# A change to a kernel

A Trainium2 kernel in raw Bass. Each change is traced through the code before it is run; then its result is given, and at the end why.

## The inputs

From the reference program:

~~~python
D_MODEL = 1024
BATCH = 1
SEQ = 256
DEPTH = 2
GRID_W = 64
N_HEADS = 16
N_KV_HEADS = 4
HEAD_DIM = D_MODEL // N_HEADS
GROUP = N_HEADS // N_KV_HEADS
Q_BLOCK = 128
ROPE_THETA = 10000.0
ATTN_QKV = N_HEADS * HEAD_DIM + 2 * N_KV_HEADS * HEAD_DIM
GLA_HEADS = 4
GLA_DK = D_MODEL // 2 // GLA_HEADS
GLA_DV = D_MODEL // GLA_HEADS
GLA_QK = GLA_HEADS * GLA_DK
GLA_V = GLA_HEADS * GLA_DV
GATE_RANK = 16
GATE_TAU = 16.0
GLA_CHUNK = 64
GLA_IN = 2 * GLA_QK + 2 * GLA_V + 2 * GATE_RANK
D_FF = 4 * D_MODEL
N_MIXERS = 2
N_ATTN = (DEPTH + 1) // 2
N_GLA = DEPTH // 2
EPS = 1e-6
N_ATTN_HEADS = 8
ATTN_HEAD_DIM = 64
ATTN_WIDTH = N_ATTN_HEADS * ATTN_HEAD_DIM
MOBA_BLOCK = 256
MOBA_TOPK = 3
Q_CHUNK = 16
CONV_WIDTH = 512
CONV_K = 3
N_BRANCH = 2
SPLIT_SIZES = (ATTN_WIDTH, ATTN_WIDTH, ATTN_WIDTH, CONV_WIDTH, CONV_WIDTH, CONV_WIDTH, D_MODEL, D_MODEL)
IN_COLS = sum(SPLIT_SIZES)
SPLIT_POINTS = tuple(int(s) for s in np.cumsum(SPLIT_SIZES)[:-1])
PEER_HEADS = 8
def setup_inputs(seed=0):
    out = dict(first_inputs(seed))
    for name, value in second_inputs(seed + 1).items():
        if name != "x":
            out[name + "_2"] = value
    return out
def setup_inputs(seed=0):
    import zlib
    import numpy as np
    out = dict(_drawn_inputs(seed))
    spreads = {}
    factors = {'attn_q_norm': 3.731, 'attn_k_norm': 3.43, 'norm2_g_2': 2.878, 'final_g_2': 2.91}
    for name, (base, spread) in spreads.items():
        noise = np.random.default_rng([zlib.crc32(name.encode()), seed]).standard_normal(out[name].shape)
        drawn = base * np.exp(spread * noise) if base else spread * noise
        out[name] = __import__('jax').numpy.asarray(drawn.astype(out[name].dtype))
    for name, factor in factors.items():
        out[name] = (out[name] * factor).astype(out[name].dtype)
    return out
~~~

## The kernel

This version passes the check below. Parts that the changes do not touch are left out, as marked.

~~~python
import math
from contextlib import ExitStack, contextmanager
import numpy as np
import concourse.bass as bass
from concourse import mybir
ALU = mybir.AluOpType
ACT = mybir.ActivationFunctionType
AX = mybir.AxisListType
F32 = mybir.dt.float32
F32R = mybir.dt.float32r
U32 = mybir.dt.uint32
P = 128
D = 1024
S = 256
T = S // P
KC = D // P
HALF = 512
# ... lines 18 to 27 left out
LAYERS = 2
# ... lines 29 to 31 left out
PH, NKEYS, DKEY, TOPK = 8, 128, 128, 16
# ... lines 33 to 37 left out
SHIFT1, SCALE1, GATE1, SHIFT2, SCALE2, GATE2 = range(6)
class Chain:
    def __init__(self, eng, sem):
        self.eng, self.sem, self.n = eng, sem, 0
# ... lines 42 to 47 left out
        for ins in many:
# ... lines 49 to 52 left out
        for ins in many:
# ... lines 54 to 65 left out
class Stage:
    def __init__(self, nc, K, mem, name):
        K.stages += 1
        self.nc, self.K, self.mem, self.name, self.used = nc, K, mem, f"{name}{K.stages}", 0
    def sb(self, name, shape, dt=F32):
        return self.mem.enter_context(self.nc.sbuf_tensor(f"{self.name}_{name}", shape, dt))
# ... lines 72 to 76 left out
    def pool_sem(self, name):
        self.K.pool_sems += 1
        return self.mem.enter_context(self.nc.semaphore(f"{self.name}_{name}",
# ... lines 80 to 85 left out
        st = Stage(nc, K, mem, name)
# ... lines 87 to 90 left out
def ring_view(K, slot, k=KC):
    return K.ring[:, slot, :].rearrange("p (k n) -> p k n", k=k)
def begin_ring(nc, K):
    K.loaded = K.used = 0
    nc.all_engine_barrier(sems_to_clear=range(K.ring_in[0].num, K.ada_out.num + 1))
def start_panels(dma, K, panels, split_done=None, first=None):
    for src, k in panels:
        before = K.loaded - SLOTS
# ... lines 99 to 105 left out
    first = K.used
# ... lines 107 to 122 left out
        loaded, made, gpsimd_own = map(st.sem, ("loaded", "made", "gpsimd_own"))
# ... lines 124 to 139 left out
def row_of(K, layer, n):
    return K.ada_dram[layer, n:n + 1, :].partition_broadcast(P)
def halves(a, n):
    t, h = n // 2, n % 2
    return a[:, 4 * h:4 * h + 4, t * P:(t + 1) * P]
def norm(nc, K, gain=None, hT=None, out=None, panels=(), there=None):
    with stage(nc, K, "norm") as st:
        xn = st.sb("xn", [P, T, D])
        plain = gain is not None or there is not None
        rows = st.sb("rows", [P, D]) if gain is not None else there if there is not None else K.mod[:, 0, :]
        ssq, ms, std, rstd = (st.sb(n, [P, T]) for n in ("ssq", "ms", "std", "rstd"))
        tp = st.ps("tp", [P, 2 * T, HALF])
        squares = tp[:].rearrange("p (t b) n -> p t (b n)", t=T)
        squared, ms_done, std_done, scaled, xn_done, turned, hi_done, loaded, stored, dve_own = map(
            st.sem, ("squared", "ms_done", "std_done", "scaled", "xn_done", "turned", "hi_done", "loaded",
                     "stored", "dve_own"))
# ... lines 156 to 214 left out
        xn = st.sb("xn", [P, T, D])
        ssq, ms, std, rstd = (st.sb(n, [P, 2, T]) for n in ("ssq", "ms", "std", "rstd"))
        tp = st.ps("tp", [P, 2 * T, HALF])
        squares = tp[:].rearrange("p (t b) n -> p t (b n)", t=T)
        (squared, ms_done, std_done, x_done, scaled, xn_done, turned, hi_done, dve_own) = map(
            st.sem, ("squared", "ms_done", "std_done", "x_done", "scaled", "xn_done", "turned", "hi_done", "dve_own"))
# ... lines 221 to 289 left out
def mlp(nc, K, hT, w_in, w_out, conditions, following=(), rows=(), scale=None):
    PAIRS = D_FF // HALF
# ... lines 292 to 294 left out
    panels = take_panels(K, 2 * PAIRS)
# ... lines 296 to 298 left out
    K.loaded = panels[0] + 2 * PAIRS
    layer, c, rows_ada, bias = conditions
    ROWS = ADA // P
# ... lines 302 to 479 left out
        self.K, self.sums, self.bank, self.xn, self.squares, self.rows, self.hT = K, sums, bank, xn, squares, rows, hT
        self.ssq = st.sb("tail_ssq", [P, T, 2])
        self.ms, self.std, self.rstd = (st.sb(f"tail_{n}", [P, T]) for n in ("ms", "std", "rstd"))
# ... lines 483 to 506 left out
    def transposes(self, pe, t):
        for h in range(2):
            pe.wait_ge(self.xn_done, 2 * t + h + 1)
            for k in range(4):
                f = (4 * h + k) * P
                mm = pe.transpose(self.bank(2 * t + h)[:, k * P:(k + 1) * P], self.xn[:, t, f:f + P], self.K.ident[:])
            mm.then_inc(self.turned, 1)
# ... lines 514 to 574 left out
def gla(nc, K, A, memory, csum, gain, own_panels, out_panels, following):
# ... lines 576 to 580 left out
    hT, shared, keysT = memory.hT, memory.shared, memory.keysT
    panels = take_panels(K, PANELS + 2)
    z0 = 2 * GLA_H * GLA_DK + 2 * GLA_H * GLA_DV
    steps = [(r, t) for r in range(2) for t in range(T)]
    order = ((0, 1, 2), (3, 2, 1))
    with stage(nc, K, "gla") as st:
# ... lines 587 to 593 left out
        ssq, ms, std, rstd = (st.sb(n, [P, GLA_H, T]) for n in ("ssq", "ms", "std", "rstd"))
# ... lines 595 to 599 left out
        with ExitStack() as early:
            def first(name, shape):
                return early.enter_context(nc.sbuf_tensor(f"{st.name}_{name}", shape, F32))
# ... lines 603 to 608 left out
        def flat(a):
            return a[:].rearrange("p a n -> p (a n)")
# ... lines 611 to 722 left out
                def transposes(m, n):
                    u = (n, 4 + n)[m == 0]
                    if m == 1:
                        pe.wait_ge(ke_done, n + 1)
                        pe.wait_ge(exped, 13 if n >= 2 else 10)
                    else:
                        pe.wait_ge(qe_done, n + 1)
                        pe.wait_ge(moved, n + 1)
                    for h in range(GLA_H):
                        mm = pe.transpose(turn(n)[:, h * P:(h + 1) * P], grown(n)[m][:, h * P:(h + 1) * P], K.ident[:])
                    mm.then_inc(turned, 1)
# ... lines 734 to 994 left out
                def normalise(half):
                    for t in range(T):
                        for h in (2 * half, 2 * half + 1):
                            ins = dve.scalar_tensor_tensor(out=o[:, t, h, :], in0=o[:, t, h, :],
                                                           scalar=rstd[:, h, t:t + 1],
                                                           in1=gate[:, t, h * GLA_DV:(h + 1) * GLA_DV], op0=ALU.mult,
                                                           op1=ALU.mult)
                        ins.then_inc(ready, 1)
# ... lines 1003 to 1042 left out
    PAIRS = N_HEADS // 2
    GROUPS = ((0, 8), (1, N_KV), (0, 8))
    hT, shared, keysT = memory.hT, memory.shared, memory.keysT
    panels = take_panels(K, PANELS + 2)
    scale = HD ** -0.5
# ... lines 1048 to 1059 left out
        ms, std, rstd = (st.sb(n, [P, 3, T, 8]) for n in ("ms", "std", "rstd"))
# ... lines 1061 to 1063 left out
        def flat(a):
            return a[:].rearrange("p a n -> p (a n)")
# ... lines 1066 to 1073 left out
        (scored, shift_done, exp_done, normed, turned, moved, pv_done, o_hi, o_moved, dve_own) = map(
            st.sem, ("scored", "shift_done", "exp_done", "normed", "turned", "moved", "pv_done", "o_hi", "o_moved",
                     "dve_own"))
# ... lines 1077 to 1144 left out
                def transposes(pair):
                    pe.wait_ge(normed, pair + 1)
                    if pair == 0:
                        pe.wait_ge(moved_in, 2 * T)
                    else:
                        pe.wait_ge(moved, pair)
                    for h in (2 * pair, 2 * pair + 1):
                        for t in range(T):
                            for k in range(T):
                                mm = pe.transpose(turn(h)[:, k, t * P:(t + 1) * P],
                                                  probs[:, h % 4, t, k * P:(k + 1) * P], K.ident[:])
                    mm.then_inc(turned, 1)
# ... lines 1157 to 1361 left out
                def normalise(pair):
                    dve.wait_ge(exp_done, 4 * (pair + 1))
                    c = slice(4 * pair, 4 * pair + 4)
                    own(dve.reciprocal(inverse[:, c], total[:, c]))
                    a = probs[:, slots_of(pair), :, :].rearrange("p h t n -> p (h t) n")
                    dve.tensor_tensor(a, a, inverse[:, c].unsqueeze(2).to_broadcast([P, 4, S]),
                                      ALU.mult).then_inc(normed, 1)
# ... lines 1369 to 1398 left out
def block_one(nc, K, A, memory):
# ... lines 1400 to 1415 left out
    norm(nc, K, gain(0, 0), hT=hT, panels=wide(w_qkv, (0, 2)))
    attention(nc, K, A, memory, gain(1, 0), own_panels=wide(w_qkv, (1,)),
              out_panels=wide(w_o, range(2)), following=pairs(0, range(2)))
    mlp(nc, K, hT, A.mlp_w_in[0], A.mlp_w_out[0], conditions(0), following=wide(w_gla, (1, 0, 2, 3)),
        rows=[(memory.shared[:, 0, :], gain(0, 1).partition_broadcast(P))])
    norm(nc, K, hT=hT, there=memory.shared[:, 0, :])
    with nc.sbuf_tensor("csum0", [P, ADA], F32) as csum:
        gla(nc, K, A, memory, csum, gain(1, 1), own_panels=wide(w_gla, (4, 5)),
            out_panels=wide(A.gla_w_o[0], range(2)), following=pairs(1, range(2)))
    mlp(nc, K, hT, A.mlp_w_in[1], A.mlp_w_out[1], conditions(1), following=wide(A.w_in_2[0], range(SLOTS)),
        rows=[(memory.shared[:, 0, :], A.final_norm.rearrange("(a n) -> a n", a=1).partition_broadcast(P)),
              (memory.shared[:, 1, :], row_of(K, 0, SCALE1)),
              (K.mod[:, 0, :], A.norm1_g_2[0:1, :].partition_broadcast(P)),
              (K.mod[:, 1, :], row_of(K, 0, SHIFT1))],
        scale=memory.shared[:, 1, :])
# ... lines 1431 to 1433 left out
        self.K = K
# ... lines 1435 to 1438 left out
        own = Chain(pool, self.own_sem)
# ... lines 1440 to 1448 left out
def mix(nc, K, A, l, hT, shared, keysT, own_panels, following):
    kinds = ["q", "k", "v", "b", "c", "h", 0, 1, 2, 3]
    PANELS = len(kinds)
    panels = take_panels(K, PANELS + 2)
    FIRST, EVERY = 9, 3
    BUFFERS = 4
    scale = HD ** -0.5
    sub_keys = A.keys_turned[l]
    with stage(nc, K, "mix") as st:
        turned = {n: st.sb(n, [P, 4, S]) for n in ("q", "k", "b", "c", "h")}
# ... lines 1459 to 1473 left out
        turn, o = rest[:, 0, 0:3 * P], rest[:, 1, 0:S]
# ... lines 1475 to 1481 left out
            st.sem, ("scored", "bias_done", "shift_done", "exp_done", "normed", "turned_probs", "moved", "pv_done",
                     "o_hi", "o_moved", "merged", "gated", "back", "dve_own"))
# ... lines 1484 to 1490 left out
        with nc.Block(no_gpsimd_drain=True) as block:
# ... lines 1492 to 1500 stand in the diff
                start_panels(sp, K, own_panels, split_done, panels[0])
                start_panels(sp, K, following, split_done, panels[0])
# ... lines 1503 to 1530 left out
                def transposes(h):
                    pe.wait_ge(normed, h + 1)
                    if h >= 1:
                        pe.wait_ge(moved, h)
                    for b in range(3):
                        mm = pe.transpose(turn[:, b * P:(b + 1) * P], probs[:, h % 2, b * P:(b + 1) * P], K.ident[:])
                    mm.then_inc(turned_probs, 1)
                def weigh(h):
                    pe.wait_ge(moved, h + 1)
                    if h == 0:
                        pe.wait_ge(bank_free, 2 * 3)
                    if h >= 2 and h % 2 == 0:
                        pe.wait_ge(o_moved, h // 2)
                    r = h % 2 * HD
                    pe.matmul(o[r:r + HD, :], v[:, 0, h * HD:(h + 1) * HD], probsT[:, h % 2, 0:S],
                              start=True, stop=False, skip_group_check=True)
                    pe.matmul(o[r:r + HD, P:S], v[:, 1, h * HD:(h + 1) * HD], probsT[:, h % 2, S:3 * P],
                              start=False, stop=True, skip_group_check=True).then_inc(pv_done, 1)
# ... lines 1549 to 1596 left out
                def turn_back(t):
                    for b in range(2):
                        pe.wait_ge(gated, 2 * t + b + 1)
                        for k in range(4):
                            f = (4 * b + k) * P
                            mm = pe.transpose(sums[:, t, b, k * P:(k + 1) * P], gates[:, 0, t, f:f + P], K.ident[:])
                        mm.then_inc(back, 1)
# ... lines 1604 to 1690 left out
                def normalise(h):
                    dve.wait_ge(exp_done, T * (h + 1))
                    c = slice(T * h, T * h + T)
                    own(dve.reciprocal(inverse[:, c], total[:, c]))
                    for t in range(T):
                        a, by = probs[:, h % 2, seen[t]], inverse[:, T * h + t:T * h + t + 1]
                        ins = dve.tensor_scalar(a, a, by, None, ALU.mult)
                    ins.then_inc(normed, 1)
# ... lines 1699 to 1727 left out
def experts(nc, K, A, l, shared, keysT, following=()):
    PAIRS = 13
    GROUP = 4
    UNITS = T * PH
    LAST = UNITS - 1
    ALL = UNITS * TOPK
    rows = A.experts_uv.rearrange("l e a d -> (l e) (a d)")
# ... lines 1735 to 1749 stand in the diff
        xn = st.sb("xn", [P, T, D])
        h2T = st.sb("h2T", [P, KC, S])
        scores = st.sb("scores", [P, T, PH, 2 * NKEYS])
        v_slot = st.sb("v_slot", [P, 8, D])
# ... lines 1754 to 1762 left out
        hot = st.sb("hot", [P, 4 * TOPK, TOPK])
# ... lines 1764 to 1766 left out
        best, e, dots, weight = (st.sb(n, [P, UNITS, TOPK]) for n in ("best", "e", "dots", "weight"))
        shift, total, inverse = (st.sb(n, [P, UNITS]) for n in ("shift", "total", "inverse"))
# ... lines 1769 to 1777 stand in the diff
        fourth = st.ps("fourth", [P, 2, HALF])
        made = (first, second)
        turn = (third, second)
        h2_ps = [a[:].rearrange("p b n -> p (b n)") for a in turn]
        def apart(s):
            return first if s < EARLY and s % 2 else fourth
        def ahead(s):
            return max(s - 2 if s <= EARLY else s - 1, -1) + 1
# ... lines 1786 to 1812 stand in the diff
            return slots[:i].count(slots[i])
# ... lines 1814 to 1823 left out
        with nc.Block() as block:
            @block.sync
# ... lines 1826 to 1832 stand in the diff
                sp.wait_ge(res_done, 3)
                sp.dma_start(there[:, 6:KC, :], source[:, 6:KC, :]).then_inc(K.ring_in[panels[2] % SLOTS], 16)
# ... lines 1835 to 1848 stand in the diff
            @block.gpsimd
            def _(pool):
                def gather(i):
                    n, j = divmod(i, TOPK)
                    pool.indirect_dma_start(
                        pair(i), None, rows,
                        bass.IndirectOffsetOnAxis(ap=at[:, n, j:j + 1], axis=0)).then_inc(pair_in[slot_of(i)], 16)
# ... lines 1856 to 1871 stand in the diff
                    if j == 0:
                        pool.wait_ge(at_ready, n + 1)
                    if i == JOIN[0]:
# ... lines 1875 to 1881 stand in the diff
                    if slot_of(i) in slots[0:i]:
                        pool.wait_ge(v_used, before(i) + 1)
                    gather(i)
            @block.vector
            def _(dve):
                own = Chain(dve, dve_own)
# ... lines 1888 to 1915 stand in the diff
                    own.several(dve.tensor_scalar(half[:, 0, 0, ks], best_at[:, 0, ks], bits, None,
# ... lines 1917 to 1974 left out
                def choose_beside(n, j, many=2):
# ... lines 1976 to 2025 left out
                    else:
                        dve.tensor_scalar(at[:, n:n + many, :], expert_f[:, 0:many], float(l * EXPERTS), None,
                                          ALU.add).then_inc(at_ready, many)
                def unit(n):
                    if n % PH == 0:
                        dve.wait_ge(h2_there, n // PH + 1)
                    for j in range(TOPK):
                        i = n * TOPK + j
# ... lines 2034 to 2049 stand in the diff
                            weigh(i // GROUP)
                weighed = [0]
                def weigh(g):
                    n, k = divmod(g, TOPK // GROUP)
                    some = slice(k * GROUP, (k + 1) * GROUP)
                    if k == 0:
                        dve.wait_ge(e_done, n + 1)
                        own(dve.reciprocal(inverse[:, n:n + 1], total[:, n:n + 1]))
                        own(dve.tensor_scalar(e[:, n, :], e[:, n, :], inverse[:, n:n + 1], None, ALU.mult))
                    dve.wait_ge(gelu_done, g + 1)
                    dve.tensor_tensor(weight[:, n, some], dots[:, n, some], e[:, n, some],
                                      ALU.mult).then_inc(weight_done, 1)
                    weighed[0] = g + 1
# ... lines 2063 to 2093 stand in the diff
                also = scores[:, 0, 4:PH, :].rearrange("p h n -> p (h n)")
                dve.wait_ge(weight_done, ALL // GROUP)
                for n, i in enumerate(BY_DVE):
                    by = weight[:, LAST, i % TOPK:i % TOPK + 1]
                    if n == 0:
                        dve.tensor_scalar(also, v_row(i), by, None, ALU.mult).then_inc(v_by_dve, 1)
# ... lines 2100 to 2108 left out
            def _(act):
                own = Chain(act, act_own)
                def square(t, n):
                    act.wait_ge(x_done, 2 * t + n + 1)
                    own(act.activation(made[t][:, n, :], K.x[:, t, n * HALF:(n + 1) * HALF], ACT.Square,
                                       accum_out=ssq[:, 2 * t + n:2 * t + n + 1]))
                    act.sem_inc(sq_done, 1)
                def spread(t):
# ... lines 2117 to 2130 stand in the diff
                    if s >= 2:
                        act.wait_ge(scored, s - 1)
                    act.activation(q[:, s % 2, cut(t)], apart(s)[:, 0, cut(t)],
                                   ACT.Copy).then_inc(q_moved, 1)
                def move_scores(s):
                    c, t = steps[s]
                    act.wait_ge(scored, s + 1)
                    a = c % 2 * NKEYS
                    act.activation(scores[:, t, c // 2, a:a + NKEYS], apart(s)[:, 1, cut(t)],
                                   ACT.Copy).then_inc(scores_moved, 1)
# ... lines 2141 to 2144 left out
                def weights(n):
                    late = LATE[n] if n < len(LATE) else ()
                    for k in range(TOPK // GROUP):
# ... lines 2148 to 2150 left out
                        act.activation(some, some, ACT.Gelu_apprx_tanh).then_inc(gelu_done, 1)
                        act.wait_ge(weight_done, g + 1)
                        if g * GROUP >= TOPK:
                            act.wait_ge(v_used, GROUP * (g + 1) - TOPK)
                        for i in range(GROUP * g, GROUP * g + GROUP):
                            if i in BY_DVE:
# ... lines 2157 to 2162 stand in the diff
                            move_scores(EARLY + g - 1)
                act.activation(std[:, T:T + 1], K.ident[:, 0:1], ACT.Sqrt)
# ... lines 2165 to 2176 stand in the diff
                move_queries(2)
                move_queries(3)
                move_scores(2)
# ... lines 2180 to 2196 stand in the diff
                        gates(1)
                    elif n % 2:
# ... lines 2199 to 2204 left out
            def _(pe):
                def residual(t, n, some):
# ... lines 2207 to 2209 left out
                    for k in some:
                        mm = pe.matmul(made[t][:, n, :], yT[:, k, t * P:(t + 1) * P],
                                       ring_view(K, out_panels[n] % SLOTS)[:, k, :], start=k == 0, stop=k == KC - 1)
                    if (t, n, some.stop) == (1, 0, 6):
# ... lines 2214 to 2225 stand in the diff
                        pe.wait_ge(K.ring_in[panels[c // 4] % SLOTS], arrived(panels[c // 4]))
                    if c == PH and some.start == 0:
                        pe.wait_ge(part_in, 16)
                    if c == 0:
                        if some.start == 0:
                            pe.wait_ge(act_moved, t + 1)
# ... lines 2232 to 2241 left out
                def score(s):
                    c, t = steps[s]
                    pe.wait_ge(q_moved, s + 1)
                    if ahead(s):
                        pe.wait_ge(scores_moved, ahead(s))
                    pe.matmul(apart(s)[:, 1, cut(t)], q[:, s % 2, cut(t)], keysT[:, c, :],
                              start=True, stop=True).then_inc(scored, 1)
                def weighted(n, k):
                    for j in range(k * GROUP, (k + 1) * GROUP):
# ... lines 2251 to 2253 left out
                        pe.wait_ge(diagonal_ready, i + 1)
                        for b in range(2):
                            mm = pe.matmul(y[n // PH][:, b, :], diagonal[:, j, :],
# ... lines 2257 to 2293 stand in the diff
                            score(EARLY + g - 1)
# ... lines 2295 to 2300 stand in the diff
        self.keysT = self.outer.enter_context(nc.sbuf_tensor(f"keysT{l}", [P, 2 * PH, P], F32))
        self.shared = self.outer.enter_context(nc.sbuf_tensor(f"shared{l}", [P, 2, D], F32))
        self.hT = Parts(self.inner, nc, f"mix{l}_hT", [P, KC, S])
def block_two(nc, K, A, memory):
    def wide(w, panels):
        return [(columns(w, n), KC) for n in panels]
    for l in range(LAYERS):
# ... lines 2308 to 2310 left out
        keysT, hT = memory.keysT, memory.hT
        with memory.inner:
            if l:
                norm(nc, K, hT=hT, panels=wide(w_in, range(2, SLOTS)))
            mix(nc, K, A, l, hT, memory.shared, keysT, own_panels=wide(w_in, range(SLOTS, 10)),
                following=[(w, 4) for w in proj] + wide(w_out, range(2)) + wide(w_query, range(2)))
        with memory.outer:
            experts(nc, K, A, l, memory.shared, keysT,
                    following=wide(A.w_in_2[l + 1], range(2)) if l + 1 < LAYERS else ())
        memory = None
def program(nc, A, out):
    K = Kept()
    K.stages = K.pool_sems = 0
    K.ada_dram = nc.dram_tensor("ada_rows", (LAYERS, 6, D), F32, kind="Internal").ap()
    with ExitStack() as kept:
        def sb(name, shape, dt=F32):
            return kept.enter_context(nc.sbuf_tensor(name, shape, dt))
# ... lines 2328 to 2333 stand in the diff
        K.places = sb("places", [P, TOPK])
        K.ring_in = [kept.enter_context(nc.semaphore(f"ring_in{n}")) for n in range(SLOTS)]
        K.keys_in = kept.enter_context(nc.semaphore("keys_in"))
        K.mod_in = kept.enter_context(nc.semaphore("mod_in"))
        K.ada_out = kept.enter_context(nc.semaphore("ada_out"))
        K.rows_in = kept.enter_context(nc.semaphore("rows_in"))
        memory = Layer(nc, 0)
        block_one(nc, K, A, memory)
        block_two(nc, K, A, memory)
# ... lines 2343 to 2349 stand in the diff
    inv = np.float32(10000.0) ** (-np.arange(0, half, 2, dtype=np.float32) / np.float32(half))
# ... lines 2351 to 2355 left out
def kernel(**inputs):
# ... lines 2357 to 2361 left out
    A = Kept()
    arrays = {}
    def declare(name, a):
        arrays[f"in_{name}_dram"] = a
        return nc.dram_tensor(f"in_{name}_dram", a.shape, _mybir.dt.from_np(a.dtype), kind="ExternalInput").ap()
    ins = {name: declare(name, _np.ascontiguousarray(inputs[name])) for name in _INS}
    ins["experts_uv"] = declare("experts_uv", _np.stack([inputs["expert_u_2"], inputs["expert_v_2"]], axis=2))
    turned = _np.asarray(inputs["sub_keys_2"]).reshape(LAYERS, 2 * PH, NKEYS, P).transpose(0, 3, 1, 2)
# ... lines 2370 to 2375 stand in the diff
    A.__dict__.update(ins)
# ... lines 2377 to 2380 left out
~~~

## The check

Each version is built for the chip and then run in the instruction-level simulator with its race detector on. The run must end, and the outputs must be finite and agree with the reference within bounds. A version can fail by a data race, a semaphore race, a deadlock, NaN or inf, wrong values, a read of memory that it has not written, or a refusal by the build. The simulator fills memory that was never written with NaN and refuses most reads of bytes that still belong to an earlier tile.

## Change 1, to the kernel above

~~~diff
--- before.py
+++ after.py
@@ -1492,9 +1492,12 @@
             @block.sync
             def _(sp):
                 sp.dma_start(conv_cols[:], A.conv_turned[l]).then_inc(small_in, 16)
-                sp.dma_start(K.mod[:, 0, :], A.norm2_g_2[l:l + 1, :].partition_broadcast(P)).then_inc(K.mod_in, 16)
+                sp.dma_start(K.cols[:, 0, :], A.norm2_turned[l]).then_inc(K.mod_in, 16)
                 sp.wait_ge(K.ada_out, 16 * (l + 1))
-                sp.dma_start(K.mod[:, 1, :], row_of(K, l, SHIFT2)).then_inc(K.mod_in, 16)
+                for n, r in ((1, SHIFT2), (2, SCALE2)):
+                    sp.dma_start(K.cols[:, n, :], K.ada_dram[l, r, :].rearrange("(k p) -> p k", p=P),
+                                 allow_slow_non_contiguous=True
+                                 ).then_inc(K.mod_in, 16)
                 for n in range(2):
                     some = slice(n * PH, (n + 1) * PH)
                     sp.dma_start(keysT[:, some, :], sub_keys[:, some, :]).then_inc(K.keys_in, 16)
@@ -1735,15 +1738,21 @@
     BY_DVE = range(ALL - 2, ALL)
     out_panels, panels = take_panels(K, 2), take_panels(K, SLOTS)
     queries = [(A.w_query_2[l][:, n * HALF:(n + 1) * HALF].rearrange("(k p) n -> p k n", p=P), KC) for n in (2, 3)]
-    steps = [(4 * panel + c, t) for panel, t in ((0, 0), (1, 0), (0, 1), (2, 0), (1, 1), (3, 0), (2, 1), (3, 1))
-             for c in range(4)]
-    EARLY = PH
+    steps = [(c, t) for cs, t in ((range(6), 0), (range(4), 1), (range(6, 12), 0), (range(4, 8), 1),
+                                  (range(12, 16), 0), (range(8, 16), 1)) for c in cs]
+    EARLY = 6
     FIRST, MORE = PAIRS - 4, PAIRS - 2
-    JOIN = (2 * FIRST, 2 * FIRST + 2 + 3 * MORE)
-    BORROWED = JOIN[1] + 2 + 5 * PAIRS
-    slots = [*(2 * [*range(FIRST)]), *range(FIRST, MORE), *(3 * [*range(MORE)]), *range(MORE, PAIRS)]
+    JOIN = (2 * FIRST, 2 * FIRST + 2 + 4 * MORE)
+    BORROWED = JOIN[1] + 2 + 4 * PAIRS
+    slots = [*(2 * [*range(FIRST)]), *range(FIRST, MORE), *(4 * [*range(MORE)]), *range(MORE, PAIRS)]
     slots += [n % PAIRS for n in range(ALL - len(slots))]
-    LATE = [range(n, n + TOPK // GROUP) for n in range(EARLY, 2 * T * PH, TOPK // GROUP)]
+    LATE = [range(n, min(n + TOPK // GROUP, len(steps))) for n in range(EARLY, len(steps), TOPK // GROUP)]
+    CHOICES = {}
+    for unit, many, first, dots in ((1, 1, 5, 6), (2, 1, 11, 14), (3, 1, 28, 12), (4, 1, 40, 12), (5, 1, 52, 16),
+                                    (6, 1, 70, 12), (7, 1, 82, 14),
+                                    *((n, 2, (n // 2 - 1) * 2 * TOPK + TOPK // 2, TOPK) for n in range(PH, T * PH, 2))):
+        for step in range(TOPK):
+            CHOICES.setdefault(first + step * dots // TOPK, []).append((unit, step, many))
     with stage(nc, K, "experts") as st:
         yT = shared[:].rearrange("p r n -> p (r n)").rearrange("p (k n) -> p k n", k=KC)
         u_first = st.sb("u_first", [P, 2, D])
@@ -1769,9 +1778,23 @@
         ssq, base, std, rstd = (st.sb(n, [P, 2 * T]) for n in ("ssq", "base", "std", "rstd"))
         diagonal = st.sb("diagonal", [P, TOPK, P])
         extra = st.sb("extra", [P, 2, D])
-        factor1, scale2 = v_slot[:, 6, :], v_slot[:, 7, :]
+        factor1 = v_slot[:, 6, :]
+        gain2, shift2 = K.cols[:, 0, :], K.cols[:, 1, :]
+        product = hot[:].rearrange("p g j -> p (g j)")
         factor2, scaled = xn[:, 0, :], xn[:, 1, :]
         scale1 = scores[:, 0, 0:4, :].rearrange("p h n -> p (h n)")
+        ones = st.sb("ones", [P, P])
+        row_sources = [K.ada_dram[l, GATE2:GATE2 + 1, :]]
+        row_targets = [factor2]
+        if following:
+            row_sources += [A.norm1_g_2[l + 1:l + 2, :], K.ada_dram[l + 1, SHIFT1:SHIFT1 + 1, :],
+                            K.ada_dram[l + 1, SCALE1:SCALE1 + 1, :]]
+            row_targets += [K.mod[:, 0, :], K.mod[:, 1, :], scale1]
+        ROWS = len(row_sources)
+        row_parts = [slice(64 * (r // 2), 64 * (r // 2) + 1) for r in range(ROWS)]
+        row_places = [keysT[row_parts[r], r % 2 * PH:(r % 2 + 1) * PH, :].rearrange("p h n -> p (h n)")
+                      for r in range(ROWS)]
+        SPREAD = {TOPK // GROUP * PH - 2: range(0, min(2, ROWS)), TOPK // GROUP * PH - 1: range(2, ROWS)}
         first = st.ps("first", [P, 2, HALF])
         second = st.ps("second", [P, 2, HALF])
         third = st.ps("third", [P, 2, HALF])
@@ -1786,27 +1809,28 @@
         def cut(t):
             return slice(t * P, (t + 1) * P)
         def scores_for(n):
-            return {0: 2, 1: 4, 2: 8, 4: 16, 6: 24, 8: 24, 10: 24}.get(n, len(steps))
+            return {0: 2, 1: 4, 2: 6, 3: 12, 4: 14, 5: 16, 6: 22, 7: 24, 8: 24, 10: 24, 12: 28}.get(n, len(steps))
         y = (first, fourth)
         pair_in = [st.pool_sem(f"pair_in{n}") for n in range(PAIRS)]
-        (factor_in, mod_in, res_done, x_done, sq_done, base_done, std_done, scaled_x, xn_done, turned, act_moved,
+        (factor_in, res_done, x_done, sq_done, base_done, std_done, gain_there, root_spread, turned, act_moved,
          upper_moved, h2_there, first_one, first_eight, res_part, part_in) = map(
-            st.sem, ("factor_in", "mod_in", "res_done", "x_done", "sq_done", "base_done", "std_done", "scaled_x",
-                     "xn_done", "turned", "act_moved", "upper_moved", "h2_there", "first_one", "first_eight", "res_part",
+            st.sem, ("factor_in", "res_done", "x_done", "sq_done", "base_done", "std_done", "gain_there",
+                     "root_spread", "turned", "act_moved", "upper_moved", "h2_there", "first_one", "first_eight", "res_part",
                      "part_in"))
         (q_done, q_moved, scored, scores_moved, at_ready, shift_done, e_done, dots_done, gelu_done, weight_done,
-         diagonal_ready, v_used, v_by_dve, factor2_in, next_in, act_own, dve_own) = map(
+         diagonal_ready, v_used, v_by_dve, ones_there, rows_there, row_spread, row_in, act_own, dve_own) = map(
             st.sem, ("q_done", "q_moved", "scored", "scores_moved", "at_ready", "shift_done", "e_done", "dots_done",
-                     "gelu_done", "weight_done", "diagonal_ready", "v_used", "v_by_dve", "factor2_in", "next_in",
+                     "gelu_done", "weight_done", "diagonal_ready", "v_used", "v_by_dve", "ones_there", "rows_there", "row_spread", "row_in",
                      "act_own", "dve_own"))
         def ring_pair(panel, n):
             return K.ring[:, panel % SLOTS, n * 2 * D:(n + 1) * 2 * D]
         def flat(a):
             return a.rearrange("p a d -> p (a d)")
         early = [flat(u_first[:]), flat(v_slot[:, 0:2, :]), flat(v_slot[:, 2:4, :]), flat(v_slot[:, 4:6, :]),
-                 flat(extra[:]), flat(shared[:]), flat(v_slot[:, 6:8, :]), flat(K.mod[:]), flat(xn[:]),
+                 flat(extra[:]), flat(K.mod[:]), flat(xn[:]), flat(shared[:]), flat(v_slot[:, 6:8, :]),
                  *(ring_pair(panels[n // 2], n % 2) for n in range(4))]
-        late = early[0:7] + [ring_pair(panels[2 + n // 2], n % 2) for n in range(4)] + early[11:]
+        late = (early[0:5] + [ring_pair(panels[2], n) for n in range(2)] + early[7:9]
+                + [ring_pair(panels[3], n) for n in range(2)] + early[11:])
         def slot_of(i):
             return slots[i]
         def turn_of(i):
@@ -1826,7 +1850,6 @@
             def _(sp):
                 sp.wait_ge(K.ada_out, 16 * (l + 1))
                 sp.dma_start(factor1, row_of(K, l, GATE1)).then_inc(factor_in, 16)
-                sp.dma_start(scale2, row_of(K, l, SCALE2)).then_inc(mod_in, 16)
                 sp.wait_ge(res_part, 1)
                 there, (source, _) = ring_view(K, panels[2] % SLOTS), queries[0]
                 sp.dma_start(there[:, 0:6, :], source[:, 0:6, :]).then_inc(part_in, 16)
@@ -1835,14 +1858,10 @@
                 K.loaded += 1
                 sp.wait_ge(res_done, 4)
                 start_panels(sp, K, queries[1:2])
-                sp.wait_ge(v_used, BORROWED)
-                sp.dma_start(factor2, row_of(K, l, GATE2)).then_inc(factor2_in, 16)
+                sp.wait_ge(scored, len(steps))
+                for source, there in zip(row_sources, row_places):
+                    sp.dma_start(there, source).then_inc(rows_there, 16)
                 if following:
-                    sp.dma_start(K.mod[:, 0, :], A.norm1_g_2[l + 1:l + 2, :].partition_broadcast(P)
-                                 ).then_inc(next_in, 16)
-                    sp.dma_start(K.mod[:, 1, :], row_of(K, l + 1, SHIFT1)).then_inc(next_in, 16)
-                    sp.wait_ge(at_ready, UNITS)
-                    sp.dma_start(scale1, row_of(K, l + 1, SCALE1)).then_inc(next_in, 16)
                     sp.wait_ge(v_used, 1 + max(i for i in range(ALL) if slot_of(i) >= MORE))
                     sp.wait_ge(pair_in[slot_of(ALL - 1)], pair_arrived(ALL - 1))
                     start_panels(sp, K, following)
@@ -1856,16 +1875,12 @@
                 pool.wait_ge(first_one, 1)
                 gather(0)
                 pool.wait_ge(first_eight, 1)
-                for i in range(1, 5):
+                for i in range(1, 7):
                     gather(i)
                 pool.wait_ge(res_done, 2 * T)
-                gather(5)
+                gather(7)
                 pool.wait_ge(x_done, 2 * T)
-                gather(6)
                 pool.wait_ge(at_ready, 1)
-                pool.wait_ge(xn_done, 2 * T)
-                gather(7)
-                pool.wait_ge(h2_there, T)
                 gather(8)
                 for i in range(FIRST, ALL):
                     n, j = divmod(i, TOPK)
@@ -1875,7 +1890,7 @@
                         pool.wait_ge(q_done, steps.index((3, 1)) + 1)
                     elif i == JOIN[1]:
                         pool.wait_ge(q_done, steps.index((7, 1)) + 1)
-                    elif i == BORROWED + 7:
+                    elif i == BORROWED + 5:
                         pool.wait_ge(q_done, steps.index((11, 1)) + 1)
                     elif i == BORROWED + 9:
                         pool.wait_ge(q_done, steps.index((15, 1)) + 1)
@@ -1888,28 +1903,24 @@
                 def add(t, n):
                     dve.wait_ge(res_done, 2 * t + n + 1)
                     f = slice(n * HALF, (n + 1) * HALF)
-                    own(dve.tensor_tensor(xn[:, t, f], made[t][:, n, :], factor1[:, f], ALU.mult))
-                    dve.tensor_tensor(K.x[:, t, f], K.x[:, t, f], xn[:, t, f], ALU.add).then_inc(x_done, 1)
+                    own(dve.tensor_tensor(product[:, f], made[t][:, n, :], factor1[:, f], ALU.mult))
+                    dve.tensor_tensor(K.x[:, t, f], K.x[:, t, f], product[:, f], ALU.add).then_inc(x_done, 1)
                 def first_half(t):
                     dve.wait_ge(sq_done, 2 * t + 1)
                     dve.tensor_scalar(base[:, t:t + 1], ssq[:, 2 * t:2 * t + 1], 1.0 / D, EPS, ALU.mult,
                                       ALU.add).then_inc(base_done, 1)
-                def normalise(t):
+                def spread_root(t):
                     dve.wait_ge(std_done, t + 1)
                     own(dve.reciprocal(rstd[:, t:t + 1], std[:, t:t + 1]))
                     dve.wait_ge(x_done, 2 * t + 2)
-                    for f in (0, HALF):
-                        dve.scalar_tensor_tensor(
-                            out=xn[:, t, f:f + HALF], in0=K.x[:, t, f:f + HALF], scalar=rstd[:, t:t + 1],
-                            in1=K.mod[:, 0, f:f + HALF], op0=ALU.mult, op1=ALU.mult).then_inc(scaled_x, 1)
-                    for f in (0, HALF):
-                        dve.wait_ge(scaled_x, 1 + 2 * t + f // HALF + 1)
-                        dve.tensor_tensor(xn[:, t, f:f + HALF], xn[:, t, f:f + HALF], K.mod[:, 1, f:f + HALF],
-                                          ALU.add).then_inc(xn_done, 1)
-                    if t == 0:
-                        dve.wait_ge(turned, 2)
-                        dve.tensor_copy(halves(h2T, 1),
-                                        turn[0][:, 1, :].rearrange("p (k n) -> p k n", k=4)).then_inc(upper_moved, 1)
+                    dve.tensor_scalar(diagonal[:, t, :], K.ident[:], rstd[:, t:t + 1], None,
+                                      ALU.mult).then_inc(root_spread, 1)
+                def take_upper():
+                    dve.wait_ge(turned, 2)
+                    for k in range(4, KC):
+                        ins = dve.tensor_scalar(h2T[:, k, cut(0)], turn[0][:, 1, (k - 4) * P:(k - 3) * P],
+                                                gain2[:, k:k + 1], shift2[:, k:k + 1], ALU.mult, ALU.add)
+                    ins.then_inc(upper_moved, 1)
                 def experts_of(ks, width, wanted_by):
                     k = ks.stop - ks.start
                     bits = {8: 3, TOPK: 4}[width]
@@ -2034,16 +2045,10 @@
                         dve.wait_ge(pair_in[slot_of(i)], pair_arrived(i))
                         dve.tensor_tensor_reduce(u_row(i), u_row(i), h2_ps[n // PH], 1.0, 0.0, ALU.mult,
                                                  ALU.add, dots[:, n, j:j + 1]).then_inc(dots_done, 1)
-                        if GROUP <= i < GROUP + 6:
-                            for step in range(3 * (i - GROUP), min(3 * (i - GROUP) + 3, TOPK)):
-                                choose_beside(1, step, many=1)
-                        first, step = divmod(i - TOPK // 2, 2 * TOPK)
-                        if first == 0:
-                            step -= 2
-                        if first >= 0 and 0 <= step < TOPK and 2 * first + 3 < UNITS:
-                            choose_beside(2 * first + 2, step)
-                        if i == GROUP - 1:
-                            weigh(0)
+                        for chosen, step, many in CHOICES.get(i, ()):
+                            choose_beside(chosen, step, many)
+                        if n == 0 and j % GROUP == GROUP - 1:
+                            weigh(i // GROUP)
                         if j % GROUP == (0 if n < 4 else 1) and i // GROUP > weighed[0]:
                             weigh(i // GROUP - 1)
                         if n == LAST and j in (TOPK - GROUP - 1, TOPK - 1):
@@ -2063,31 +2068,32 @@
                 def give_x(t, sums_of):
                     own(dve.tensor_tensor(scaled, sums_of, factor2, ALU.mult))
                     own(dve.tensor_tensor(K.x[:, t, :], K.x[:, t, :], scaled, ALU.add))
-                dve.wait_ge(K.mod_in, 32 * (l + 1))
-                dve.wait_ge(mod_in, 16)
-                dve.scalar_tensor_tensor(out=K.mod[:, 0, :], in0=scale2, scalar=1.0, in1=K.mod[:, 0, :],
-                                         op0=ALU.add, op1=ALU.mult).then_inc(scaled_x, 1)
-                dve.wait_ge(scaled_x, 1)
+                dve.memset(ones[:], 1.0).then_inc(ones_there, 1)
+                dve.wait_ge(K.mod_in, 48 * (l + 1))
+                dve.scalar_tensor_tensor(out=gain2, in0=K.cols[:, 2, :], scalar=1.0, in1=gain2, op0=ALU.add,
+                                         op1=ALU.mult).then_inc(gain_there, 1)
+                dve.wait_ge(gain_there, 1)
                 dve.wait_ge(factor_in, 16)
                 add(0, 0)
                 first_half(0)
                 add(0, 1)
-                normalise(0)
+                spread_root(0)
+                take_upper()
                 choose_first_eight()
                 add(1, 0)
                 all_sums()
                 first_half(1)
                 add(1, 1)
                 choose_second_eight()
-                normalise(1)
+                spread_root(1)
                 for n in range(LAST):
                     unit(n)
                     if n == PH + 3:
                         dve.wait_ge(v_used, TOPK * PH)
-                        dve.wait_ge(factor2_in, 16)
+                        dve.wait_ge(row_in, 2)
                         give_x(0, y[0][:].rearrange("p b n -> p (b n)"))
                 if following:
-                    dve.wait_ge(next_in, 16 * 3)
+                    dve.wait_ge(row_in, 2 * ROWS)
                     own(dve.scalar_tensor_tensor(out=K.mod[:, 0, :], in0=scale1, scalar=1.0, in1=K.mod[:, 0, :],
                                                  op0=ALU.add, op1=ALU.mult))
                 unit(LAST)
@@ -2117,14 +2123,14 @@
                     act.wait_ge(base_done, t + 1)
                     act.activation(std[:, t:t + 1], ssq[:, 2 * t + 1:2 * t + 2], ACT.Sqrt, scale=1.0 / D,
                                    bias=base[:, t:t + 1]).then_inc(std_done, 1)
-                def take_turned(t, n=0):
+                def take_turned(t, n):
                     act.wait_ge(turned, 2 * t + n + 1)
-                    act.activation(halves(h2T, 2 * t + n), turn[t][:, n, :].rearrange("p (k n) -> p k n", k=4),
-                                   ACT.Copy).then_inc((act_moved, upper_moved)[n], 1)
-                def copy_h2(t):
-                    act.wait_ge(act_moved, t + 1)
-                    act.wait_ge(upper_moved, t + 1)
-                    act.activation(h2_ps[t], xn[:, t, :], ACT.Copy).then_inc(h2_there, 1)
+                    if (t, n) == (0, 0):
+                        act.wait_ge(gain_there, 1)
+                    for k in range(4 * n, 4 * n + 4):
+                        ins = act.activation(h2T[:, k, cut(t)], turn[t][:, n, k % 4 * P:(k % 4 + 1) * P], ACT.Identity,
+                                             scale=gain2[:, k:k + 1], bias=shift2[:, k:k + 1])
+                    ins.then_inc((act_moved, upper_moved)[n], 1)
                 def move_queries(s):
                     c, t = steps[s]
                     act.wait_ge(q_done, s + 1)
@@ -2157,6 +2163,13 @@
                                 continue
                             act.activation(diagonal[:, i % TOPK, :], K.ident[:], ACT.Copy,
                                            scale=weight[:, n, i % TOPK:i % TOPK + 1]).then_inc(diagonal_ready, 1)
+                        for r in SPREAD.get(g, ()):
+                            for b in range(2):
+                                act.wait_ge(row_spread, 2 * r + b + 1)
+                                if r == 0:
+                                    act.wait_ge(v_used, BORROWED)
+                                act.activation(row_targets[r][:, b * HALF:(b + 1) * HALF], fourth[:, b, :],
+                                               ACT.Copy).then_inc(row_in, 1)
                         if k < len(late):
                             move_queries(late[k])
                         if EARLY < EARLY + g <= len(steps):
@@ -2165,12 +2178,11 @@
                 square(0, 0)
                 square(0, 1)
                 spread(0)
-                take_turned(0)
+                take_turned(0, 0)
                 move_queries(0)
                 move_queries(1)
                 move_scores(0)
                 move_scores(1)
-                copy_h2(0)
                 square(1, 0)
                 square(1, 1)
                 spread(1)
@@ -2180,17 +2192,12 @@
                 gates(0)
                 move_queries(4)
                 move_scores(3)
+                take_turned(1, 0)
+                take_turned(1, 1)
                 move_queries(5)
                 move_scores(4)
-                take_turned(1, 0)
-                take_turned(1, 1)
-                copy_h2(1)
-                move_queries(6)
+                act.activation(std[:, T:T + 1], K.ident[:, 0:1], ACT.Gelu_apprx_tanh)
                 move_scores(5)
-                act.activation(std[:, T:T + 1], K.ident[:, 0:1], ACT.Gelu_apprx_tanh)
-                move_queries(7)
-                move_scores(6)
-                move_scores(7)
                 for n in range(LAST):
                     weights(n)
                     if n == 0:
@@ -2214,12 +2221,19 @@
                         mm.then_inc(res_part, 1)
                     if some.stop == KC:
                         mm.then_inc(res_done, 1)
-                def transposes(t, n):
-                    pe.wait_ge(xn_done, 2 * t + n + 1)
-                    for k in range(4):
-                        f = (4 * n + k) * P
-                        mm = pe.transpose(turn[t][:, n, k * P:(k + 1) * P], xn[:, t, f:f + P], K.ident[:])
-                    mm.then_inc(turned, 1)
+                def transposes(t):
+                    pe.wait_ge(root_spread, t + 1)
+                    for k in range(KC):
+                        mm = pe.matmul(turn[t][:, k // 4, k % 4 * P:(k % 4 + 1) * P], K.x[:, t, k * P:(k + 1) * P],
+                                       diagonal[:, t, :], start=True, stop=True)
+                        if k % 4 == 3:
+                            mm.then_inc(turned, 1)
+                def turn_back(t):
+                    pe.wait_ge(act_moved, t + 1)
+                    pe.wait_ge(upper_moved, t + 1)
+                    for k in range(KC):
+                        mm = pe.transpose(turn[t][:, k // 4, k % 4 * P:(k % 4 + 1) * P], h2T[:, k, cut(t)], K.ident[:])
+                    mm.then_inc(h2_there, 1)
                 def project_step(s, some=range(KC)):
                     c, t = steps[s]
                     if c % 4 == 0 and some.start == 0:
@@ -2257,37 +2271,42 @@
                                            v_row(i)[:, b * HALF:(b + 1) * HALF],
                                            start=n % PH == 0 and j == 0, stop=False, skip_group_check=True)
                         mm.then_inc(v_used, 1)
+                def spread_row(r, b):
+                    if (r, b) == (0, 0):
+                        pe.wait_ge(ones_there, 1)
+                        pe.wait_ge(scores_moved, len(steps))
+                    pe.wait_ge(rows_there, 16 * ROWS)
+                    if r:
+                        pe.wait_ge(row_in, 2 * (r - 1) + b + 1)
+                    pe.matmul(fourth[:, b, :], ones[row_parts[r], :], row_places[r][:, b * HALF:(b + 1) * HALF],
+                              start=True, stop=True).then_inc(row_spread, 1)
                 residual(0, 0, range(0, KC))
                 residual(0, 1, range(0, KC))
                 residual(1, 0, range(0, 6))
-                transposes(0, 0)
-                transposes(0, 1)
+                transposes(0)
                 project_step(0)
                 project_step(1)
                 pe.wait_ge(K.keys_in, 32 * l + 32)
                 score(0)
                 score(1)
                 residual(1, 0, range(6, KC))
+                turn_back(0)
                 residual(1, 1, range(0, KC))
                 project_step(2)
                 project_step(3)
                 score(2)
                 project_step(4)
                 score(3)
+                transposes(1)
                 project_step(5)
                 score(4)
-                transposes(1, 0)
-                transposes(1, 1)
-                project_step(6)
+                turn_back(1)
                 score(5)
-                project_step(7)
-                score(6)
-                score(7)
                 pe.wait_ge(scores_moved, EARLY)
                 for n in range(UNITS):
                     late = LATE[n] if n < len(LATE) else ()
                     if n == PH:
-                        pe.wait_ge(scores_moved, len(steps))
+                        pe.wait_ge(row_in, 2 * ROWS)
                     for k in range(TOPK // GROUP):
                         g = n * TOPK // GROUP + k
                         if EARLY < EARLY + g <= len(steps):
@@ -2295,6 +2314,9 @@
                         if k < len(late):
                             project_step(late[k])
                         weighted(n, k)
+                        for r in SPREAD.get(g, ()):
+                            for b in range(2):
+                                spread_row(r, b)
 class Layer:
     def __init__(self, nc, l):
         self.outer, self.inner = ExitStack(), ExitStack()
@@ -2328,6 +2350,7 @@
         K.ring = sb("ring", [P, SLOTS, PANEL])
         K.x = sb("x", [P, T, D])
         K.mod = sb("mod", [P, 2, D])
+        K.cols = sb("cols", [P, 3, KC])
         K.ident = sb("ident", [P, P])
         K.ada = sb("ada", [P, LAYERS, ADA // P])
         K.far = sb("far", [P, 3 * P])
@@ -2343,7 +2366,7 @@
         norm(nc, K, A.final_g_2.rearrange("(a n) -> a n", a=1), out=out)
 _INS = ["x", "norm_mix", "norm_mlp", "attn_w_qkv", "attn_q_norm", "attn_k_norm", "attn_w_o", "gla_w_in",
         "gla_w_gate_up", "gla_b_gate", "gla_out_norm", "gla_w_o", "mlp_w_in", "mlp_w_out", "final_norm",
-        "c_2", "norm1_g_2", "norm2_g_2", "b_ada_2", "w_in_2", "w_attn_proj_2",
+        "c_2", "norm1_g_2", "b_ada_2", "w_in_2", "w_attn_proj_2",
         "w_conv_proj_2", "w_out_2", "w_query_2", "final_g_2"]
 def rope_table():
     half = HD // 2
@@ -2370,6 +2393,8 @@
     ins["keys_turned"] = declare("keys_turned", _np.ascontiguousarray(turned))
     turned = _np.asarray(inputs["conv_w_2"]).reshape(LAYERS, CONV_K, 4, P).transpose(0, 3, 1, 2)
     ins["conv_turned"] = declare("conv_turned", _np.ascontiguousarray(turned))
+    turned = _np.asarray(inputs["norm2_g_2"]).reshape(LAYERS, KC, P).transpose(0, 2, 1)
+    ins["norm2_turned"] = declare("norm2_turned", _np.ascontiguousarray(turned))
     turned = _np.asarray(inputs["w_ada_2"]).transpose(0, 2, 1).reshape(LAYERS, P, ADA // P, D)
     ins["ada_turned"] = declare("ada_turned", _np.ascontiguousarray(turned))
     ins["rope_table"] = declare("rope_table", rope_table())
~~~

### Trace

1. The diff, hunk by hunk.
- `mix`, sync queue: three DMAs into `K.cols` on `K.mod_in` replace two into `K.mod`.
- `experts`, constants: new `steps`, `EARLY = 6`, `JOIN`, `BORROWED`, `slots`, `LATE`, and a `CHOICES` table that times the expert choice.
- Buffers: `gain2`, `shift2`, `product` (over `hot`), `ones`, row sources, `row_places` (inside `keysT`), `SPREAD`.
- `scores_for`, the semaphore list, and the `early`/`late` pair buffers.
- Sync and gpsimd: row DMAs on `rows_there`, gather order, one JOIN index.
- Vector: `add` through `product`, `spread_root`, `take_upper`, the `CHOICES` loop, earlier `weigh` in unit 0.
- Scalar: `take_turned` applies gain and shift; row spreading; a new preamble.
- Tensor: transposes by a diagonal, `turn_back`, `spread_row`, a new preamble. The rest adds `K.cols` and `norm2_turned`.

2. Mod columns. Three DMAs per layer give 48, and the DVE waits `dve.wait_ge(K.mod_in, 48 * (l + 1))`. `gain2` is written with `gain_there`; the DVE and ACT both wait for 1 before reading it. `[P, 3, KC]` matches the source views `[P, KC]`. Closed.

3. Steps. The lists hold 6+4+6+4+4+8 = 32 entries, every (c, t) once. Indices: (3,1)=9, (7,1)=19, (11,1)=27, (15,1)=31.

4. Slots. FIRST=9, MORE=11, PAIRS=13. JOIN = (18, 64), BORROWED = 66+52 = 118. Position 18 has slot 9, 64 has slot 11, 118 has 52 % 13 = 0, 123 has slot 5, 127 has slot 9. Slots 5 and 6 turn late into panel 2, whose last reader is (11,1); `elif i == BORROWED + 5` waits for it. Slots 9 and 10 turn into panel 3, covered at BORROWED+9. The counts of `turn_of` agree.

5. Early gathers. Slot 5 is `K.mod`, no longer loaded for this stage. Slot 6 is `xn`, whose use in `add` moved to `product`. Slot 7 is `shared`, under `yT`, held by `res_done` 4. Slot 8 contains `factor1`, held by `x_done` 4. Closed.

6. Does `turn_back(t)` overwrite PSUM still being read? It waits `act_moved` and `upper_moved` at t+1, which follow the ACT and DVE reads of `turn[t]`. For t=1 the bank is `second`, also `made[1]`; `transposes(1)` waits `root_spread` 2, which the DVE reaches after `std_done` and `x_done`, so the residual readers are past. Closed.

7. Row spreading. The row DMAs into `keysT` wait `scored` 32, so every score matmul has read it. `rows_there` is awaited at the full 16·ROWS. `ones[row_parts[r], :]` and `row_places[r]` start on the same partition, 0 or 64. The tensor engine reaches g=30 after `weighted(7, 2)`, where `v_used` becomes 124 ≥ 118, so the ACT wait on BORROWED is met. `spread_row` for r ≥ 1 waits for the prior copy of the same half through `row_in`. The use of `fourth` as `y[1]` starts behind `row_in` 2·ROWS. Closed.

8. The preamble. PE scores 0 to 5 are issued before unit 0, and ACT moves 0 to 5 before `weights(0)`. `take_turned(1, …)` stands before `move_queries(5)`, and PE has `transposes(1)` before `project_step(5)`, whose other inputs precede it. No cycle shows here.

9. Steady-state score supply. ACT runs per g: Gelu, `act.wait_ge(weight_done, g + 1)`, diagonals, `move_queries(late[k])`, then `move_scores(EARLY + g - 1)` for g in 1..26. So with g = G finished, `scores_moved` is 6+G, and finishing G needs `weigh(G)` on the DVE.

10. Which groups has the DVE weighed when each choice starts? In unit 0, `weigh(i // GROUP)` runs at i = 3, 7, 11, 15, giving groups 0 to 3. In units 1 to 3 it runs at j % 4 == 0: i=16 has 4 > 4 false; i=20 gives group 4; i=24 group 5; i=28 group 6. From unit 4 on it runs one dot later. In `unit`, the `CHOICES` loop stands before these lines, so a choice at i=28 runs before `weigh(6)`.

11. Choice needs against supply, from `scores_for`:
- unit 1 at i=5: needs 4, six are moved in the preamble.
- unit 2 at i=11: needs 6, met by the preamble.
- unit 3 at i=28: needs 12; last weighed is group 5, so supply is 6+5 = 11.
- unit 4 at i=40: needs 14; group 8 was weighed at 36, supply 14.
- unit 5 at i=52: needs 16; group 11, supply 17.
- unit 6 at i=70: needs 22; group 16 was weighed at 69, supply 22.
- unit 7 at i=82: needs 24; group 19 was weighed at 81, supply 25.
Only unit 3 comes up short, by one.

12. Is the need of 12 real? Unit 3 is t=0, head 3, so c = 6 and 7; their step indices are 10 and 11, so twelve moved scores are needed. `move_scores(11)` is at g=6 on ACT, behind `weight_done` ≥ 7. The seventh increment is `weigh(6)`, issued by the DVE at i=28 after the choice. If the choice waits at its first step, the DVE waits for ACT and ACT for the DVE.

13. Does the choice wait at its first step? The body of `choose_beside` is left out. For unit 3 the entry is 28 + step·12//16, so steps 0 and 1 both fall at i=28 and step 2 at 29, after `weigh(6)`. A wait at step 0 or 1 deadlocks; one from step 2 on would not.
The old timing fits a wait at the first step: old units 6 and 7 start at i=72, with group 16 weighed, supply 8+16 = 24 and need 24, exact. This supports a wait at step 0 without proving it.

14. Could something else release ACT? `weight_done` is raised only by `weigh` in the printed lines, and the DVE queue is in order: the Trainium skill's VectorE and ScalarE queues are strict FIFO, so the later `weigh(6)` cannot overtake a blocked wait. ACT likewise cannot run `move_scores(11)` ahead of its wait. PE's `score(11)` at g=6 is available, so the cycle is between DVE and ACT alone.

15. Weighing. The remaining places closed: buffers, banks and row semaphores are ordered. The space growth is small (512 bytes for `ones`, 96 for `K.cols`). The one fault is the choice for unit 3 at dot 28, one moved score short; it is certain on every schedule if the hidden wait stands at the first or second step. The forecast is a stop in unit 1 of layer 0, with DVE waiting on `scores_moved` 12 and ACT on `weight_done` 7. The doubt is the place of that unseen wait.

Verdict before the run: it deadlocks (chance of passing: 22 in 100).

### Result

The version deadlocked.

~~~text
DeadlockException: Deadlock detected!
simulate(): machine quiescent with 49 timeline(s) still parked — deadlock:
  core 0 I-5512: parked on SemWait { wait: SyncWait { sync_type: semaphore, id: 168, ant_name: Some("experts10_scored"), wait_mode: sem_ge_imm, wait_value: Some(32), wait_reg: None }, receive_overhead_ns: 0 }
  core 0 I-5661: parked on SemWait { wait: SyncWait { sync_type: semaphore, id: 177, ant_name: Some("experts10_v_used"), wait_mode: sem_ge_imm, wait_value: Some(25), wait_reg: None }, receive_overhead_ns: 8 }
  core 0 I-6831: parked on SemWait { wait: SyncWait { sync_type: semaphore, id: 169, ant_name: Some("experts10_scores_moved"), wait_mode: sem_ge_imm, wait_value: Some(12), wait_reg: None }, receive_overhead_ns: 7 }
[cut]
~~~

## Trying a fix

Step 11 found this one-short choice, and step 12 its cycle: I-6831 waits for `experts10_scores_moved` 12, with 11 supplied when dot 28 starts unit 3. The `v_used` 25 and `scored` 32 waits belong to other lines of the message and likely follow; the rest is cut.

~~~diff
--- before.py
+++ after.py
@@ -1749,5 +1749,5 @@
     LATE = [range(n, min(n + TOPK // GROUP, len(steps))) for n in range(EARLY, len(steps), TOPK // GROUP)]
     CHOICES = {}
-    for unit, many, first, dots in ((1, 1, 5, 6), (2, 1, 11, 14), (3, 1, 28, 12), (4, 1, 40, 12), (5, 1, 52, 16),
+    for unit, many, first, dots in ((1, 1, 5, 6), (2, 1, 11, 14), (3, 1, 29, 11), (4, 1, 40, 12), (5, 1, 52, 16),
                                     (6, 1, 70, 12), (7, 1, 82, 14),
                                     *((n, 2, (n // 2 - 1) * 2 * TOPK + TOPK // 2, TOPK) for n in range(PH, T * PH, 2))):
~~~

At dot 29 `weigh(6)` is already issued, so group 6 can supply the twelfth score. With 11 dots the last step stays at 29 + 165 // 16 = 39, before unit 4 at 40 and the gathers of unit 3 at 48. The other entries have enough supply, units 4 and 6 exactly enough. The main risk is a later race or wrong value, in the row spreading or the borrowed buffers, that the stop has hidden. Chance of passing: 77 in 100.

The patched version passed the check.

The pass bears out that unit 3 started one dot too early; the patched version was not run on a chip. The patch cures the fault: the choice now follows `weigh(6)`. It gives up dot 28 as the start and fits the 16 steps of unit 3 into 11 dots instead of 12, ending at dot 39 as before. The feared later fault in the row spreading or the borrowed buffers did not show in the check.

## Why change 1 failed

The rule comes from the code and the message: a wait must not stand in an in-order queue ahead of the instruction that indirectly supplies its count. The Trainium skill's page on hangs lists unsatisfiable semaphore waits as a cause. Before the change `EARLY = PH` and the old order of `steps` protected these lines: the choice at dot 10, which covered units 2 and 3, needed 8, all moved in advance, and dots 40 and 72 needed 16 and 24 and had 8 + 8 and 8 + 16. A chip would hang too (not run).

The trace in hindsight. The forecast of the trace was right. Step 11 decided it, with steps 10 and 12 giving the order and the cycle; these hold on a recount. Step 1 misnames the changed gather index, which is `BORROWED + 5` and not a JOIN index, as step 4 has it. Step 13 rested on the left-out body of `choose_beside`, inferring the wait's place from the old zero slack; the message's wait for 12 supports it, and the patched version passes with the first steps one dot later. Step 4 rested on `turn_of`; the pass found nothing there. ScalarE's parked wait stays unshown. No second fault appeared.

To carry over. When a change lowers the number of results moved in advance, reorders the results, or moves a consumer's start or a release, count for each start what it needs against what the producer's loop has released, using the exact order of the release and the wait inside that iteration.
